# A change to a kernel

A Trainium2 kernel in raw Bass. Each change is traced through the code before it is run; then its result is given, and at the end why.

## The inputs

From the reference program:

~~~python
D_MODEL = 1024
BATCH = 1
SEQ = 256
DEPTH = 2
PLE_DIM = 256
N_EVEN = (DEPTH + 1) // 2
N_ODD = DEPTH // 2
D_FF = 2816
NORM_EPS = 1e-6
LN_EPS = 1e-5
GM_CHUNK = 128
GM_HEADS = 8
GM_HEAD_DIM = 128
GM_WIDTH = GM_HEADS * GM_HEAD_DIM
SSD_HEAD_DIM = 64
SSD_HEADS = 16
SSD_INNER = SSD_HEADS * SSD_HEAD_DIM
SSD_GROUPS = 2
SSD_STATE = 128
SSD_CONV = 4
SSD_CHUNK = 128
SSD_CONV_CH = SSD_INNER + 2 * SSD_GROUPS * SSD_STATE
HYB_IN = 2 * GM_WIDTH + SSD_INNER + SSD_CONV_CH + SSD_HEADS
HYB_OUT = GM_WIDTH + SSD_INNER
MLA_HEADS = 16
MLA_NOPE = 128
MLA_ROPE = 64
MLA_V = 128
MLA_Q_LORA = 256
MLA_KV_LORA = 128
MLA_QK = MLA_NOPE + MLA_ROPE
MLA_IN = MLA_Q_LORA + MLA_KV_LORA + MLA_ROPE
ROPE_BASE = 10000.0
ATTN_BLOCK = 128
kernel_name = "hybrid_gmlp_ssd_mla_macaron"
~~~

The reference program's inputs, by name, type and shape:

~~~text
x: float32 [1, 256, 1024]
p: float32 [2, 1, 256, 256]
positions: int32 [1, 256]
ffn1_pre_g: float32 [2, 1024]
ffn1_w_in: float32 [2, 1024, 5632]
ffn1_w_down: float32 [2, 2816, 1024]
ffn1_post_g: float32 [2, 1024]
mix_pre_g: float32 [2, 1024]
mix_post_g: float32 [2, 1024]
ffn2_pre_g: float32 [2, 1024]
ffn2_w_in: float32 [2, 1024, 5632]
ffn2_w_down: float32 [2, 2816, 1024]
ffn2_post_g: float32 [2, 1024]
ple_pre_g: float32 [2, 1024]
ple_w_gate: float32 [2, 1024, 1024]
ple_w_proj: float32 [2, 256, 1024]
ple_post_g: float32 [2, 1024]
hyb_w_in: float32 [1, 1024, 4624]
gm_ln_g: float32 [1, 1024]
gm_ln_b: float32 [1, 1024]
gm_w_s: float32 [1, 8, 128, 128]
gm_b_s: float32 [1, 8, 128]
ssd_conv_w: float32 [1, 4, 1536]
ssd_conv_b: float32 [1, 1536]
ssd_dt_bias: float32 [1, 16]
ssd_a_log: float32 [1, 16]
ssd_d: float32 [1, 16]
ssd_norm_g: float32 [1, 1024]
hyb_w_out: float32 [1, 2048, 1024]
mla_w_in: float32 [1, 1024, 448]
mla_q_norm_g: float32 [1, 256]
mla_kv_norm_g: float32 [1, 128]
mla_w_uq: float32 [1, 256, 3072]
mla_w_ukv: float32 [1, 128, 4096]
mla_w_out: float32 [1, 2048, 1024]
~~~

## The kernel

This version passes the check below. Parts that the changes do not touch are left out, as marked.

~~~python
from contextlib import ExitStack
import numpy as np
import concourse.bass as bass
from concourse import mybir
D = 1024
SEQ = 256
P = 128
D_FF = 2816
PLE = 256
BANK = 512
UNIT = 2048
RING = 3
KT = D // P
# ... lines 14 to 20 stand in the diff
CONV_CH = 1536
HEADS = 16
NOPE, ROPE, VD = 128, 64, 128
Q_LORA, KV_LORA = 256, 128
SCALE = float((NOPE + ROPE) ** -0.5)
ROPE_BASE = 10000.0
NEG = -1.0e30
STAGES = [("ffn", 0), ("hyb", 0), ("ffn", 1), ("ple", 0), ("ffn", 2), ("mla", 0), ("ffn", 3), ("ple", 1)]
N_UNITS = {"ffn": FFN_UNITS, "hyb": 26, "ple": 5, "mla": 15}
def hybrid_trunk(nc, stages, a, out):
# ... lines 31 to 35 left out
    for s, (kind, _) in enumerate(stages):
        first[s] = n_units
        n_units += N_UNITS[kind]
    NS = len(stages)
    ctx = ExitStack()
    with ctx:
        base = 16512
        at = [base]
        def place(name, shape, dt=f32, offset=None):
            size = int(np.prod(shape[1:])) * (2 if dt == bf16 else 4)
            if offset is None:
                offset = at[0]
                at[0] += (size + 31) // 32 * 32
            return nc.alloc_sbuf_tensor_at(name, shape, dt, offset=offset)
        raw = place("raw", [P, RING, UNIT])
# ... lines 51 to 58 stand in the diff
        h = place("h", [P, 2, D])
        PG = place("PG", [P, D])
        QG = place("QG", [P, D])
        hn_at = at[0]
        hn = place("hn", [P, 2, D])
        junk = place("junk", [P, 2, D])
        ident = place("ident", [P, P])
        zeros = place("zeros", [P, BANK], bf16)
# ... lines 67 to 69 left out
        cmask = place("cmask", [P, 2 * P])
        cosT = place("cosT", [P, 2, ROPE // 2])
        sinT = place("sinT", [P, 2, ROPE // 2])
        mark = place("mark", [P, 8])
        s_at = at[0]
        end = 229344
        sg = place("sg", [P, 2, CHUNK], offset=s_at)
# ... lines 77 to 84 stand in the diff
        p_lo = place("p_lo", [P, 2, SEQ], f32r, offset=c_at + 8192 + 4096)
        PS = ctx.enter_context(nc.psum_tensor("PS", [P, 8, BANK], f32))
        A, B, C, T = 0, 1, 2, 3
        def acc(t):
            return PS[:, 4 + 2 * t:6 + 2 * t, :]
        sems = {}
        def sem(name):
            if name not in sems:
                sems[name] = ctx.enter_context(nc.semaphore(name))
            return sems[name]
# ... lines 95 to 100 stand in the diff
        def link(eng, name, ins):
            chains[name] += 1
            ins.then_inc(sem(name), 1)
            eng.wait_ge(sem(name), chains[name])
        def unit_at(n, k, step):
            return n if k is None else k * step + n
        def load_unit(sp, n, k=None, step=0):
            if n >= RING:
                sp.wait_ge(sem("w_hi"), unit_at(n - RING + 1, k, step))
                sp.wait_ge(sem("w_lo"), unit_at(n - RING + 1, k, step))
            if k is None:
# ... lines 112 to 115 left out
        def split_hi(act, n, k=None, step=0):
            if n >= n_units:
                return
            rounds = 16 * (n // RING + 1)
            act.wait_ge(sem(f"raw{n % RING}"), rounds if k is None else k * (16 * step // RING) + rounds)
            if n >= RING:
                act.wait_ge(sem("w_used"), unit_at(n - RING + 1, k, step))
            act.activation(WH[:, n % RING, :], raw[:, n % RING, :], ACT.Copy).then_inc(sem("w_hi"), 1)
        def split_lo(dve, n, k=None, step=0):
            if n >= n_units:
                return
            dve.wait_ge(sem("w_hi"), unit_at(n + 1, k, step))
            dve.tensor_tensor(WL[:, n % RING, :], raw[:, n % RING, :], WH[:, n % RING, :],
                              ALU.subtract).then_inc(sem("w_lo"), 1)
        def split_lo_half(eng, n, part):
            eng.wait_ge(sem("w_hi"), n + 1)
            cols = slice(part * UNIT // 2, (part + 1) * UNIT // 2)
            return eng.tensor_tensor(WL[:, n % RING, cols], raw[:, n % RING, cols], WH[:, n % RING, cols], ALU.subtract)
        def splitter(eng, split):
            done = [0]
            def split_to(n):
                while done[0] <= n:
                    split(eng, done[0])
                    done[0] += 1
            return done, split_to
        def whole(tile, n):
            return tile[:, n % RING, :]
        def product(pe, out_ap, xh, xl, wh, wl, start, stop):
            pe.matmul(out_ap, xh, wh, start=start, stop=False)
            pe.matmul(out_ap, xl, wh, start=False, stop=False)
            return pe.matmul(out_ap, xh, wl, start=False, stop=stop)
        def tok(t):
            return slice(t * P, (t + 1) * P)
        def split_done(pe, n, k=None, step=0):
            pe.wait_ge(sem("w_lo"), unit_at(n + 1, k, step))
        def lagged(units):
            units = list(units)
            order = [(units[0], 0)]
            for j in range(1, len(units)):
                order += [(units[j], 0), (units[j - 1], 1)]
            return order + [(units[-1], 1)]
        def wide(pe, n, t, bank, xh, xl, kt, start, stop, done=None, k=None, step=0, middle=None):
            split_done(pe, n, k, step)
            wh = whole(WH, n).rearrange("p (k n) -> p k n", k=2)
            wl = whole(WL, n).rearrange("p (k n) -> p k n", k=2)
            for c in range(2):
                if c and middle is not None:
                    middle()
                for q in range(2):
                    ins = product(pe, PS[:, bank + c, :], xh[:, kt + q, tok(t)], xl[:, kt + q, tok(t)],
                                  wh[:, q, c * BANK:(c + 1) * BANK], wl[:, q, c * BANK:(c + 1) * BANK],
                                  start and q == 0, stop and q == 1)
                if (t, c) == (1, 1):
                    ins.then_inc(sem("w_used"), 1)
                elif done:
                    ins.then_inc(sem(done), 1)
        def col(s, t, what):
# ... lines 173 to 179 stand in the diff
            return slice(a_ * BANK, (a_ + 1) * BANK)
        def source(s, t, b):
            n = 2 * t + b
            if stages[s][0] == "ple":
                return gsb[:, t, half(b)], sem("ple_done"), 4 * sum(k == "ple" for k, _ in stages[:s]) + n + 1
            if n == 3:
                return PS[:, 7, :], sem("w_used"), first[s] + N_UNITS[stages[s][0]]
            return PS[:, 4 + n, :], sem("out_done"), 3 * sum(k != "ple" for k, _ in stages[:s]) + n + 1
        def post_square(act, s, t):
            for b in range(2):
                if stages[s][0] == "ple":
                    ple_sigmoid(act, s, t, b)
            for b in range(2):
                src, ready, value = source(s, t, b)
                act.wait_ge(ready, value)
                act.activation(junk[:, t, half(b)], src, ACT.Square, scale=1.0 / 32 / post_factor(s),
                               accum_out=col(s, t, POST_SQ + b)).then_inc(sem("post_sq"), 1)
        def h_ready(eng, s, t, b=1):
            if s:
                eng.wait_ge(sem("h_new"), 4 * (s - 1) + 2 * t + b + 1)
            else:
                eng.wait_ge(sem(f"x_loaded{t}"), 16)
        def pre_square(act, s, t):
            h_ready(act, s, t)
            act.activation(junk[:, t, :], h[:, t, :], ACT.Square, scale=1.0 / 32, accum_out=col(s, t, SQ))\
               .then_inc(sem("pre_sq"), 1)
# ... lines 206 to 211 stand in the diff
            dve.wait_ge(ready, value)
            dve.wait_ge(sem("post_sq"), 4 * s + 2 * t + b + 1)
            if (t, b) == (0, 0):
                dve.wait_ge(sem("pg"), 16 * (s + 1))
            dve.tensor_tensor(hn[:, t, half(b)], src, PG[:, half(b)], ALU.mult).then_inc(sem("post_y"), 1)
# ... lines 217 to 223 stand in the diff
            dve.wait_ge(sem("post_y"), 4 * s + 2 * t + b + 1)
            dve.scalar_tensor_tensor(h[:, t, half(b)], hn[:, t, half(b)], col(s, t, POST_RS), h[:, t, half(b)],
                                     ALU.mult, ALU.add).then_inc(sem("h_new"), 1)
        def behind(dve, s, t):
            if s >= 0:
                if stages[s][0] == "ple":
                    ple_product(dve, s, t, 0)
# ... lines 231 to 247 left out
        def transpose_x(pe, s, t, halves=(0, 1)):
            for a_ in halves:
                pe.wait_ge(sem("hn_done"), 4 * s + 2 * t + a_ + 1)
                for q in range(4):
                    kt = 4 * a_ + q
# ... lines 253 to 255 left out
        def next_x(pe, s):
            if s + 1 < NS:
                return lambda: transpose_x(pe, s + 1, 0)
# ... lines 259 to 264 left out
        def x_high(act, s, t, halves=(0, 1)):
            for a_ in halves:
                act.wait_ge(sem("x_tr"), 4 * s + 2 * t + a_ + 1)
                act.activation(x_half(XH, t, a_), x_psum(s, t, a_), ACT.Copy).then_inc(sem("x_hi"), 1)
# ... lines 269 to 298 left out
        def boundary_dve(dve, s, done, split_to):
# ... lines 300 to 309 left out
            if stages[s][0] != "mla":
                split_to(m + 2)
        def boundary_pool(pool, s):
# ... lines 313 to 316 left out
                return
            for t in range(1 if stages[s][0] == "mla" else 2):
                inverse_rms(pool, s, t)
        def load_gains(pool, s):
            if s:
                pool.wait_ge(sem("post_y"), 4 * s)
            pool.dma_start(PG[:, :], a["post_g"][s, :].partition_broadcast(P)).then_inc(sem("pg"), 16)
# ... lines 324 to 489 stand in the diff
            if s + 1 < NS and stages[s + 1][0] == "mla":
                h_ready(pool, s, 1)
                mla_early(pool)
            if s + 1 < NS and stages[s + 1][0] == "ple":
                h_ready(pool, s, 1)
                pool.dma_start(p_raw[:, :, :], a["p_t"][stages[s + 1][1]].rearrange("(k p) n -> p k n", p=P))\
                    .then_inc(sem("p_loaded"), 16)
        def ple_pe(pe, s):
            i, u = stages[s][1], first[s]
            pe.wait_ge(sem("p_lo"), i + 1)
            for t in range(2):
                pe.wait_ge(sem("post_sq"), 4 * (s - 1) + 2 * t + 2)
                pe.wait_ge(sem("post_y"), 4 * (s - 1) + 2 * t + 2)
                wide(pe, u, t, 4 + 2 * t, p_hi, p_lo, 0, True, True)
            for j, t in [(0, 0), (0, 1), (1, 0), (2, 0), (3, 0), (1, 1), (2, 1), (3, 1)]:
                if j == 0:
                    x_there(pe, s, t, 1)
                wide(pe, u + 1 + j, t, 2 * t, XH, XL, 2 * j, j == 0, j == 3, "ple_gate" if j == 3 else None,
                     middle=(lambda: transpose_x(pe, s, 1)) if (j, t) == (0, 0) else None)
        def ple_sigmoid(act, s, t, b):
# ... lines 510 to 512 left out
            else:
                act.wait_ge(sem("w_used"), first[s] + 5)
            act.wait_ge(sem("pre_rs"), 2 * s + t + 1)
            act.activation(gsb[:, t, half(b)], PS[:, n, :], ACT.Sigmoid, scale=col(s, t, RS)).then_inc(sem("ple_sig"), 1)
        def ple_product(dve, s, t, b):
            n = 2 * t + b
            dve.wait_ge(sem("ple_sig"), 4 * stages[s][1] + n + 1)
# ... lines 520 to 566 left out
        CW, CB, BS = smc(0, 48), smc(48, 12), smc(60, 8)
# ... lines 568 to 593 left out
        def hyb_pe(pe, s):
            u = first[s]
            def gemm(idx, parts=(0, 1)):
# ... lines 597 to 599 left out
                for j, t in order:
# ... lines 601 to 606 left out
                    wh = whole(WH, n).rearrange("p (k n) -> p k n", k=4)
                    wl = whole(WL, n).rearrange("p (k n) -> p k n", k=4)
                    for q in range(4):
                        if (idx, j, t, q) == (0, 1, 0, 3):
                            transpose_x(pe, s, 1, (0,))
                        kt = 4 * j + q
                        ins = product(pe, PS[:, PAIR[idx] + t, :], XH[:, kt, tok(t)], XL[:, kt, tok(t)],
                                      wh[:, q, :], wl[:, q, :], kt == 0, kt == KT - 1)
                    if t == 1:
                        ins.then_inc(sem("w_used"), 1)
# ... lines 617 to 673 left out
            def transpose_out(src, t, done):
# ... lines 675 to 677 left out
                ins.then_inc(sem(done), 1)
            def out_unit(j, t):
# ... lines 680 to 684 left out
                wide(pe, u + 18 + j, t, 4 + 2 * t, CH, CL, 2 * j, j == 0, j == 7, "out_done" if j == 7 else None,
                     middle=next_x(pe, s) if (j, t) == (7, 1) else None)
# ... lines 687 to 772 left out
        def hyb_act(act, s, done, split_to):
            u = first[s]
            def evacuate(idx):
                act.wait_ge(sem("w_used"), u + 2 * idx + 2)
                if idx in XBC:
                    if idx:
                        act.wait_ge(sem("hy_trx"), idx)
                    dst, f = xt[:, :, :], ACT.Copy
                elif idx in Z:
                    dst, f = zs[:, :, (idx - 3) * BANK:(idx - 2) * BANK], ACT.Silu
                elif idx in V:
                    dst, f = vt[:, :, (idx - 5) * BANK:(idx - 4) * BANK], ACT.Gelu_apprx_tanh
                else:
                    if idx == 8:
                        act.wait_ge(sem("hy_trx"), 3)
                    dst, f = ug[:, idx - 7, :, :], ACT.Gelu_apprx_tanh
                if idx == 0:
                    act.wait_ge(sem("pre_rs"), 2 * s + 2)
# ... lines 791 to 793 left out
            def first_tap(j):
# ... lines 795 to 799 left out
                for q in range(4):
                    c = 4 * j + q
                    ins = act.activation(ca[:, q, :], cx[:, c, 0:SEQ], ACT.Identity, bias=CB[:, c:c + 1],
                                         scale=CW[:, 4 * c:4 * c + 1])
                ins.then_inc(sem("hy_t0"), 1)
            def conv_silu(j):
                act.wait_ge(sem("hy_ca"), j + 1)
                act.activation(cx[:, 4 * j:4 * j + 4, 3:3 + SEQ], ca[:, :, :], ACT.Silu).then_inc(sem("hy_conv"), 1)
# ... lines 808 to 810 left out
            def copy_xs(t):
                act.wait_ge(sem("hy_back"), t + 1)
                act.activation(xs[:, t, :], flat_pair(CT), ACT.Copy).then_inc(sem("hy_xs"), 1)
            def out_high(t, base, tr, hi):
                act.wait_ge(sem(tr), t + 1)
                act.activation(CH[:, base:base + 8, tok(t)],
                               pair(CT).rearrange("p a (k n) -> p (a k) n", n=P), ACT.Copy).then_inc(sem(hi), 1)
            split_to(u + 2)
            act.wait_ge(sem("hy_dtw"), 16)
            act.activation(dt_hi[:, :, :], dt_w[:, :, :], ACT.Copy).then_inc(sem("hy_dth"), 1)
# ... lines 821 to 858 left out
            act.activation(Btok[:, :], PS[:, C, 0:2 * P], ACT.Copy).then_inc(sem("hy_bt"), 1)
# ... lines 860 to 877 left out
            act.activation(stT[:, :, :], pair(CT), ACT.Copy).then_inc(sem("hy_stv"), 1)
# ... lines 879 to 883 left out
        def hyb_dve(dve, s, done, split_to):
# ... lines 885 to 887 left out
            def conv_input(j):
                dve.wait_ge(sem("hy_trx"), j + 1)
                dve.tensor_copy(cx[:, 4 * j:4 * j + 4, 3:3 + SEQ], PS[:, CT:CT + 2, :]
                                .rearrange("p a (k n) -> p (a k) n", n=SEQ)).then_inc(sem("hy_cx"), 1)
# ... lines 892 to 951 left out
            def out_low(t, base, hi, lo):
                dve.wait_ge(sem(hi), t + 1)
                dve.tensor_tensor(CL[:, base:base + 8, tok(t)], pair(CT).rearrange("p a (k n) -> p (a k) n", n=P),
                                  CH[:, base:base + 8, tok(t)], ALU.subtract).then_inc(sem(lo), 1)
            def gated(t):
                dve.wait_ge(sem("hy_yd"), 2 * t + 2)
                dve.wait_ge(sem("hy_skip"), t + 1)
                dve.tensor_tensor(xs[:, t, :], flat_pair(P0), xs[:, t, :], ALU.add).then_inc(sem("hy_y"), 1)
# ... lines 960 to 967 left out
            dve.tensor_tensor(dt_lo[:, :, :], dt_w[:, :, :], dt_hi[:, :, :], ALU.subtract).then_inc(sem("hy_dtl"), 1)
# ... lines 969 to 979 left out
            dve.tensor_copy(dtT[:, :], PS[0:HEADS, P1, 0:SEQ]).then_inc(sem("hy_dtc"), 1)
# ... lines 981 to 984 left out
            dve.wait_ge(sem("pre_rs"), 2 * s + 2)
# ... lines 986 to 1010 left out
            dve.tensor_copy(ACS, PS[:, C, 0:48]).then_inc(sem("hy_acv"), 1)
            dve.wait_ge(sem("hy_acv"), 1)
            dve.tensor_tensor(DTE, ACS[:, 32:48], ACS[:, 0:HEADS], ALU.subtract).then_inc(sem("hy_dea"), 1)
# ... lines 1014 to 1026 left out
            dve.tensor_tensor(cbm[:, :, :], PS[:, T, :].rearrange("p (n l) -> p n l", l=P),
                              tri[:, :].unsqueeze(1).broadcast_to([P, 4, P]), ALU.mult).then_inc(sem("hy_cbm"), 1)
# ... lines 1029 to 1078 left out
        def hyb_pool(pool, s):
# ... lines 1080 to 1088 left out
            for c in range(2):
# ... lines 1090 to 1092 left out
                link(pool, "pool_chain", pool.tensor_scalar(RV, MV.rearrange("p (h q) -> p h q", q=2)[:, :, 1], LN_EPS, None,
                                                            ALU.add))
# ... lines 1095 to 1098 left out
                link(pool, "pool_chain", pool.tensor_tensor(vt[:, c, :], vt[:, c, :], gm_g[:, :], ALU.mult))
                pool.tensor_tensor(vt[:, c, :], vt[:, c, :], gm_b[:, :], ALU.add).then_inc(sem("hy_v"), 1)
            pool.wait_ge(sem("w_used"), first[s] + 18)
# ... lines 1102 to 1105 left out
                link(pool, "pool_chain", pool.tensor_scalar(rs, ms, 1.0 / 512, EPS, ALU.mult, ALU.add))
# ... lines 1107 to 1127 left out
        LSQ, LRS = msm[:, 0:4], msm[:, 4:8]
# ... lines 1129 to 1150 left out
        def piece_ready(eng, s, n):
            if PIECES[n][2] is None:
                eng.wait_ge(sem("ml_X"), sum(PIECES[i][2] is None for i in range(n + 1)))
            else:
                eng.wait_ge(sem("w_used"), first[s] + PIECES[n][2] + 1)
        def piece_filled(ins, n):
            ins.then_inc(sem("ml_X" if PIECES[n][2] is None else "w_used"), 1)
        def mla_pe(pe, s):
# ... lines 1159 to 1164 left out
            for j, t in lagged(range(2)):
# ... lines 1166 to 1168 left out
                wh = whole(WH, u + j).rearrange("p (k n) -> p k n", k=4)
                wl = whole(WL, u + j).rearrange("p (k n) -> p k n", k=4)
                x_there(pe, s, t, j)
                for q in range(4):
# ... lines 1173 to 1176 left out
                    kt = 4 * j + q
                    ins = product(pe, PS[:, 2 * t, 0:448], XH[:, kt, tok(t)], XL[:, kt, tok(t)],
                                  wh[:, q, 0:448], wl[:, q, 0:448], kt == 0, kt == KT - 1)
                if t == 1:
                    ins.then_inc(sem("w_used"), 1)
                elif j == 1:
                    ins.then_inc(sem("ml_in"), 1)
            def rope_queries(t):
# ... lines 1185 to 1187 left out
                wh = whole(WH, u + 2).rearrange("p (k n) -> p k n", k=2)
                wl = whole(WL, u + 2).rearrange("p (k n) -> p k n", k=2)
# ... lines 1190 to 1195 left out
            def values(t, part):
# ... lines 1197 to 1199 left out
                for c in range(2):
                    cols = slice((2 * part + c) * BANK, (2 * part + c + 1) * BANK)
# ... lines 1202 to 1204 left out
            def turned(n, unit, kts, h0, base):
                piece_emptied(pe, n)
                split_done(pe, unit)
                wh = whole(WH, unit).rearrange("p (k n) -> p k n", k=kts)
                wl = whole(WL, unit).rearrange("p (k n) -> p k n", k=kts)
# ... lines 1210 to 1239 left out
            def scores(hd):
# ... lines 1241 to 1243 left out
                for t in range(2):
                    n = (t + 1) * P
                    dst = PS[:, hd % 2, t * P:t * P + n]
# ... lines 1247 to 1265 left out
            def out_unit(j, t):
                pe.wait_ge(sem("ml_Olo"), j + 1)
                wide(pe, u + 7 + j, t, 4 + 2 * t, CH, CL, 2 * j, j == 0, j == 7, "out_done" if j == 7 else None,
                     middle=next_x(pe, s) if (j, t) == (7, 1) else None)
# ... lines 1270 to 1298 left out
        def empty(n, op):
            def four(tile, h0):
                return tile[:, h0:h0 + 4, :].rearrange("p (a h) n -> p a (h n)", a=2)
            if n in (V00, V01, V10, V11):
                t, part = n // V10, n % 2 == (0 if n < V10 else 1)
                dst = vv[:, t, part * 1024:(part + 1) * 1024].rearrange("p (a n) -> p a n", a=2)
            elif n < Q0:
                dst = four(kT, 4 * (n - K0))
            elif n in (R0, R1):
                dst = four(qrT, 4 * (n - R0))
            else:
                dst = four(qT, 4 * (Q0, Q1, Q2, Q3).index(n))
            return op(dst, piece_view(n))
        def mla_act(act, s, done, split_to):
            u = first[s]
            split_to(u + 2)
            def latent_squares(t):
                if t == 0:
                    act.wait_ge(sem("ml_in"), 1)
                else:
                    act.wait_ge(sem("w_used"), u + 2)
                act.wait_ge(sem("pre_rs"), 2 * s + t + 1)
                act.activation(junk[:, t, 0:Q_LORA], PS[:, 2 * t, 0:Q_LORA], ACT.Square, scale=col(s, t, RS),
                               accum_out=LSQ[:, t:t + 1])
                act.activation(junk[:, t, Q_LORA:Q_LORA + KV_LORA], PS[:, 2 * t, Q_LORA:Q_LORA + KV_LORA], ACT.Square,
                               scale=col(s, t, RS), accum_out=LSQ[:, 2 + t:3 + t]).then_inc(sem("ml_sq"), 1)
# ... lines 1325 to 1328 left out
            def take(n):
                piece_ready(act, s, n)
                empty(n, lambda dst, src: act.activation(dst, src, ACT.Copy)).then_inc(sem("ml_XA"), 1)
# ... lines 1332 to 1361 left out
            def copy_pT(hd):
# ... lines 1363 to 1365 left out
                act.activation(pT[:, hd % 2, :], PS[:, C, 0:3 * P], ACT.Copy).then_inc(sem("ml_PTe"), 1)
# ... lines 1367 to 1380 left out
        def mla_dve(dve, s, done, split_to):
# ... lines 1382 to 1413 left out
            def latents_low(t):
# ... lines 1415 to 1417 left out
                dve.tensor_copy(krT[:, tok(t)], PS[:, 2 * t + 1, 384:512]).then_inc(sem("ml_krT"), 1)
# ... lines 1419 to 1475 left out
            for j in range(8):
# ... lines 1477 to 1484 left out
                dve.tensor_tensor(CL[:, 2 * j:2 * j + 2, :], PS[:, T, :].rearrange("p (k n) -> p k n", n=SEQ),
                                  CH[:, 2 * j:2 * j + 2, :], ALU.subtract).then_inc(sem("ml_Olo"), 1)
# ... lines 1487 to 1490 left out
        def mla_pool(pool, s):
            for t in range(2):
                pool.wait_ge(sem("ml_sq"), t + 1)
                pool.tensor_scalar(LRS[:, t:t + 1], LSQ[:, t:t + 1], 1.0 / Q_LORA, EPS, ALU.mult, ALU.add)
                link(pool, "pool_chain", pool.tensor_scalar(LRS[:, 2 + t:3 + t], LSQ[:, 2 + t:3 + t], 1.0 / KV_LORA, EPS,
                                                            ALU.mult, ALU.add))
                both = LRS[:, t:t + 3:2]
                link(pool, "pool_chain", pool.tensor_tensor(both, both, nhalf[:, 0:2], ALU.pow))
                pool.tensor_scalar(both, both, col(s, t, RS), None, ALU.mult).then_inc(sem("ml_rs"), 1)
# ... lines 1500 to 1522 left out
        def prelude_act(act):
# ... lines 1524 to 1527 left out
            act.activation(sh[:, :, :], ang[:, :, :], ACT.Sin, scale=0.5).then_inc(sem("rope_sin"), 1)
# ... lines 1529 to 1543 left out
        def prelude_dve_end(dve):
# ... lines 1545 to 1548 left out
            dve.tensor_scalar(cosT[:, :, :], sh[:, :, :], -2.0, 1.0, ALU.mult, ALU.add).then_inc(sem("rope_done"), 1)
# ... lines 1550 to 1556 left out
        def _(sp):
            sp.dma_start(h[:, 0, :], a["x"][tok(0), :]).then_inc(sem("x_loaded0"), 16)
            load_unit(sp, 0)
            load_unit(sp, 1)
            sp.dma_start(h[:, 1, :], a["x"][tok(1), :]).then_inc(sem("x_loaded1"), 16)
# ... lines 1562 to 1569 left out
            for t in range(2):
                for b in range(2):
                    h_ready(sp, NS, t, b)
                    sp.dma_start(out[tok(t), half(b)], h[:, t, half(b)]).then_inc(sem("stored"), 16)
# ... lines 1574 to 1598 left out
        def _(act):
            done, split_to = splitter(act, split_hi)
# ... lines 1601 to 1606 left out
        def _(dve):
            done, split_to = splitter(dve, split_lo)
# ... lines 1609 to 1611 left out
            boundary_dve(dve, NS, done, split_to)
        def idle_products(pe, n):
            for _ in range(n):
                pe.matmul(PS[:, 7, :], zeros[:, 0:P], zeros[:, :], start=True, stop=True)
        @block.tensor
        def _(pe):
            pe.wait_ge(sem("consts"), 1)
            idle_products(pe, 16)
            for s, (kind, _) in enumerate(stages):
                if s == 0 or stages[s - 1][0] == "ple":
                    transpose_x(pe, s, 0)
                if s == 0:
                    idle_products(pe, 4)
                PES[kind](pe, s)
def units_of(w, kts, cols):
    K, N = w.shape
    v = w.reshape(K // (kts * P), kts, P, N // cols, cols)
# ... lines 1629 to 1644 stand in the diff
    z = w_in[:, 2 * GM_W:2 * GM_W + SSD_IN]
    xbc = w_in[:, 2 * GM_W + SSD_IN:2 * GM_W + SSD_IN + CONV_CH]
    return [units_of(c, 4, CHUNK) for c in (xbc, z, v, u)] + [units_of(w_out, 2, D)]
def mla_units(w_in, w_uq, w_ukv, w_out):
    pad = np.zeros((D, BANK - w_in.shape[1]), w_in.dtype)
    q = w_uq.reshape(Q_LORA, HEADS, NOPE + ROPE)
    kv = w_ukv.reshape(KV_LORA, HEADS, NOPE + VD)
    return [units_of(np.concatenate([w_in, pad], axis=1), 4, BANK),
            units_of(q[:, :, NOPE:].reshape(Q_LORA, HEADS * ROPE), 2, D),
            units_of(kv[:, :, NOPE:].reshape(KV_LORA, HEADS * VD), 1, UNIT),
            units_of(kv[:, :, :NOPE].reshape(KV_LORA, HEADS * NOPE), 1, UNIT),
            units_of(q[:, :, :NOPE].reshape(Q_LORA, HEADS * NOPE), 2, D),
            units_of(w_out, 2, D)]
def mixer_arrays(w):
    dt_w = w["hyb_w_in"][0][:, 2 * GM_W + SSD_IN + CONV_CH:]
    conv_w = w["ssd_conv_w"][0].T.reshape(CONV_CH // P, P, 4).transpose(1, 0, 2).reshape(P, -1)
    conv_b = w["ssd_conv_b"][0].reshape(CONV_CH // P, P).T
# ... lines 1662 to 1688 left out
    return np.concatenate(out, axis=0)
# ... lines 1690 to 1716 left out
~~~

## The check

Each version is built for the chip and then run in the instruction-level simulator with its race detector on. The run must end, and the outputs must be finite and agree with the reference within bounds. A version can fail by a data race, a semaphore race, a deadlock, NaN or inf, wrong values, a read of memory that it has not written, or a refusal by the build. The simulator fills memory that was never written with NaN and refuses most reads of bytes that still belong to an earlier tile.

## Change 1, to the kernel above

~~~diff
--- before.py
+++ after.py
@@ -14,7 +14,6 @@
 EPS = 1e-6
 LN_EPS = 1e-5
 CHUNK = 512
-FULL = D_FF // CHUNK
 FFN_UNITS = 33
 GM_W = 1024
 SSD_IN = 1024
@@ -51,8 +50,8 @@
         WH = place("WH", [P, RING, UNIT], f32r)
         WL = place("WL", [P, RING, UNIT], f32r)
         x_at = at[0]
-        XH = place("XH", [P, KT, SEQ], f32r)
-        XL = place("XL", [P, KT, SEQ], f32r)
+        X = place("X", [P, KT, 2, SEQ], f32r)
+        XH, XL = X[:, :, 0, :], X[:, :, 1, :]
         c_at = at[0]
         CH = place("CH", [P, 16, SEQ], f32r)
         CL = place("CL", [P, 16, SEQ], f32r)
@@ -77,8 +76,11 @@
         act_h = place("act_h", [P, 2, CHUNK], offset=s_at + 4096)
         HH = place("HH", [P, 4, SEQ], f32r, offset=c_at)
         HL = place("HL", [P, 4, SEQ], f32r, offset=c_at + 4096)
-        TH = place("TH", [P, 2, SEQ], f32r, offset=s_at + 8192)
-        TL = place("TL", [P, 2, SEQ], f32r, offset=s_at + 8192 + 2048)
+        sgb = place("sgb", [P, 2, SEQ], offset=s_at + 8192)
+        actb = place("actb", [P, 2, SEQ], offset=s_at + 8192 + 2048)
+        rs_row = place("rs_row", [P, SEQ], offset=s_at + 8192 + 4096)
+        BH = place("BH", [P, 4, SEQ], f32r, offset=s_at + 20480)
+        BL = place("BL", [P, 4, SEQ], f32r, offset=s_at + 20480 + 4096)
         gsb = place("gsb", [P, 2, D], offset=s_at + 8192)
         p_raw = place("p_raw", [P, 2, SEQ], offset=c_at + 8192)
         p_hi = place("p_hi", [P, 2, SEQ], f32r, offset=c_at + 8192 + 2048)
@@ -95,6 +97,7 @@
         for name in ("raw0", "raw1", "raw2", "w_hi", "w_lo", "w_used", "x_loaded0", "x_loaded1", "consts", "pg", "qg",
                      "out_done", "ple_done", "post_sq", "post_y", "post_rs", "h_new", "pre_sq", "pre_rs", "hn_done",
                      "x_tr", "x_hi", "x_lo", "gate", "silu", "up", "acted", "h_tr", "h_hi", "h_lo",
+                     "rs_tr", "rs_there", "b_gate", "b_scaled", "b_silu", "b_act", "b_hi", "b_lo",
                      "act_chain", "dve_chain", "pool_chain", "stored"):
             sem(name)
         chains = {"dve_chain": 0, "pool_chain": 0}
@@ -173,7 +176,7 @@
             c = (2 * s + t) * 8 + what
             return stat[:, c:c + 1]
         SQ, RS = 0, 1
-        POST_RS, POST_SQ = 2, 3
+        POST_RS, POST_SQ, POST_EPS = 2, 3, 5
         def post_factor(s):
             return 0.5 if stages[s][0] == "ffn" else 1.0
         def half(a_):
@@ -206,6 +209,9 @@
         def inverse_rms(pool, s, t):
             pool.wait_ge(sem("pre_sq"), 2 * s + t + 1)
             link(pool, "pool_chain", pool.tensor_scalar(col(s, t, RS), col(s, t, SQ), 1.0, EPS, ALU.mult, ALU.add))
+            if stages[s][0] == "ffn":
+                link(pool, "pool_chain", pool.tensor_scalar(col(s, t, POST_EPS), col(s, t, RS),
+                                                            EPS / post_factor(s) ** 2, None, ALU.mult))
             pool.tensor_tensor(col(s, t, RS), col(s, t, RS), nhalf[:, 0:1], ALU.pow).then_inc(sem("pre_rs"), 1)
         def gained(dve, s, t, b):
             src, ready, value = source(s, t, b)
@@ -217,7 +223,8 @@
         def post_inverse_rms(pool, s, t):
             pool.wait_ge(sem("post_sq"), 4 * s + 2 * t + 2)
             link(pool, "pool_chain", pool.tensor_scalar(col(s, t, POST_RS), col(s, t, POST_SQ), col(s, t, POST_SQ + 1),
-                                                        EPS / post_factor(s) ** 2, ALU.add, ALU.add))
+                                                        col(s, t, POST_EPS) if stages[s][0] == "ffn" else EPS,
+                                                        ALU.add, ALU.add))
             pool.tensor_tensor(col(s, t, POST_RS), col(s, t, POST_RS), nhalf[:, 0:1], ALU.pow)\
                 .then_inc(sem("post_rs"), 1)
         def update_h(dve, s, t, b):
@@ -324,166 +331,249 @@
             if s + 1 < NS:
                 pool.wait_ge(sem("hn_done"), 4 * s + 4)
                 pool.dma_start(QG[:, :], a["pre_g"][s + 1, :].partition_broadcast(P)).then_inc(sem("qg"), 16)
-        def ffn_chunk_pe(pe, f, s, g, c, k=None, half=False):
-            def n2(t):
-                v = 12 * f + 2 * c + t + 1
-                return v if k is None else k * 2 + v
-            def n1(d=0):
-                v = 6 * f + c + 1 - d
-                return v if k is None else k + v
-            start = c == 0 and k is None
-            width = CHUNK // 2 if half else CHUNK
-            units = 1 if half else 2
-            per = KT // units
-            pairs = [(j, t) for j in range(2 * units) for t in range(2)]
-            for j, t in lagged(range(4)) if start else pairs:
-                up, part = j // units, j % units
-                if start and (j, t) == (0, 1):
+        SLOTS = 4
+        def ffn_start_pe(pe, f, s, u):
+            for j, t in lagged(range(4)):
+                up, part = j // 2, j % 2
+                if (j, t) == (0, 1):
                     transpose_x(pe, s, 1, (1,))
-                n = g + j
-                split_done(pe, n, k, 6)
-                wh = whole(WH, n).rearrange("p (k n) -> p k n", k=per)
-                wl = whole(WL, n).rearrange("p (k n) -> p k n", k=per)
-                if start and not up:
+                n = u + j
+                split_done(pe, n)
+                wh = whole(WH, n).rearrange("p (k n) -> p k n", k=4)
+                wl = whole(WL, n).rearrange("p (k n) -> p k n", k=4)
+                if not up:
                     x_there(pe, s, t, part)
-                if up and part == 0 and t == 0 and not start:
-                    pe.wait_ge(sem("h_lo"), n1(1))
                 if up and part == 0 and t == 1:
-                    pe.wait_ge(sem("silu"), n2(0))
+                    pe.wait_ge(sem("silu"), 2 * f + 1)
                 bank = (C, A)[t] if up else (A, B)[t]
-                for q in range(per):
-                    if start and (j, t, q) == (1, 0, per - 1):
+                for q in range(4):
+                    if (j, t, q) == (1, 0, 3):
                         transpose_x(pe, s, 1, (0,))
-                    kt = part * per + q
-                    ins = product(pe, PS[:, bank, 0:width], XH[:, kt, tok(t)], XL[:, kt, tok(t)],
+                    kt = part * 4 + q
+                    ins = product(pe, PS[:, bank, :], XH[:, kt, tok(t)], XL[:, kt, tok(t)],
                                   wh[:, q, :], wl[:, q, :], kt == 0, kt == KT - 1)
                 if t == 1:
                     ins.then_inc(sem("w_used"), 1)
-                elif part == units - 1:
+                elif part == 1:
                     ins.then_inc(sem("up" if up else "gate"), 1)
-            return n2, n1
-        def ffn_down_pe(pe, g, j, t, k=None):
-            wide(pe, g + j, t, 4 + 2 * t, HH, HL, 2 * j, False, False, None, k, 6)
-        def ffn_transpose_pe(pe, n2, kts=4):
+        def rs_row_pe(pe, s):
+            pe.wait_ge(sem("pre_rs"), 2 * s + 2)
             for t in range(2):
-                pe.wait_ge(sem("acted"), n2(t))
-            for q in range(kts):
+                ins = pe.matmul(PS[:, 6, tok(t)], col(s, t, RS).broadcast_to([P, P]), ident[:, :], start=True, stop=True)
+            ins.then_inc(sem("rs_tr"), 1)
+        def block_banks(v):
+            return (A, C) if v % 2 == 0 and v > 1 else (B, T)
+        def block_count(f, v, k=None):
+            return unit_at(18 * f + v + 1, k, 4)
+        def ffn_block_pe(pe, f, u, v, n, k=None):
+            gate, up = block_banks(v)
+            split_done(pe, n, k, 6)
+            wh = whole(WH, n).rearrange("p (k n) -> p k n", k=KT)
+            wl = whole(WL, n).rearrange("p (k n) -> p k n", k=KT)
+            for part, bank in enumerate((gate, up)):
+                if v == 0:
+                    pe.wait_ge(sem("silu"), 2 * f + 2)
+                else:
+                    last = 0 if v == 1 else v - 2
+                    pe.wait_ge(sem("b_act" if part else "b_scaled"), block_count(f, last, k))
+                cols = slice(part * P, (part + 1) * P)
+                dst = PS[:, bank, 0:SEQ]
+                twice = PS[:, bank:bank + 1, 0:SEQ].broadcast_to([P, 2, SEQ])
+                for kt in range(KT):
+                    if kt == 0:
+                        pe.matmul(dst, wh[:, kt, cols], XH[:, kt, :], start=True, stop=False)
+                        pe.matmul(dst, wh[:, kt, cols], XL[:, kt, :], start=False, stop=False)
+                    else:
+                        pe.matmul(twice, wh[:, kt, cols], X[:, kt, :, :], start=False, stop=False)
+                    ins = pe.matmul(dst, wl[:, kt, cols], XH[:, kt, :], start=False, stop=kt == KT - 1)
+                ins.then_inc(sem("w_used" if part else "b_gate"), 1)
+        def ffn_down_pe(pe, f, n, d, t, k=None, last=False, middle=None):
+            if d >= 2:
+                pe.wait_ge(sem("b_lo"), block_count(f, 2 * (d - 2) + 1, k))
+            elif (d, t) == (0, 0):
+                pe.wait_ge(sem("h_lo"), f + 1)
+            high, low = (HH, HL) if d < 2 else (BH, BL)
+            wide(pe, n, t, 4 + 2 * t, high, low, 2 * (d % 2), d == 0, last, "out_done" if last else None, k, 6, middle)
+        def ffn_transpose_pe(pe, f):
+            for t in range(2):
+                pe.wait_ge(sem("acted"), 2 * f + t + 1)
+            for q in range(4):
                 for t in range(2):
-                    ins = pe.transpose(PS[:, C + q // 2, (q % 2) * SEQ + t * P:(q % 2) * SEQ + (t + 1) * P],
+                    ins = pe.transpose(PS[:, (A, C)[q // 2], (q % 2) * SEQ + t * P:(q % 2) * SEQ + (t + 1) * P],
                                        act_h[:, t, q * P:(q + 1) * P], ident[:, :])
             ins.then_inc(sem("h_tr"), 1)
         def ffn_pe(pe, s):
             f, u = stages[s][1], first[s]
-            n2, n1 = ffn_chunk_pe(pe, f, s, u, 0)
-            for b in range(4, 8):
-                pe.matmul(PS[:, b, :], zeros[:, 0:P], zeros[:, :], start=True, stop=False)
-            ffn_transpose_pe(pe, n2)
-            with pe.Fori(0, FULL - 1) as k:
-                n2, n1 = ffn_chunk_pe(pe, f, s, u + 4, 1, k)
-                for j in range(2):
+            ffn_start_pe(pe, f, s, u)
+            rs_row_pe(pe, s)
+            ffn_block_pe(pe, f, u, 0, u + 4)
+            ffn_transpose_pe(pe, f)
+            ffn_block_pe(pe, f, u, 1, u + 5)
+            for d in range(2):
+                for t in range(2):
+                    ffn_down_pe(pe, f, u + 6 + d, d, t)
+            with pe.Fori(0, 3) as k:
+                for i in range(2):
+                    n = u + 8 + 3 * i
+                    ffn_block_pe(pe, f, u, 2 + 2 * i, n, k)
+                    ffn_block_pe(pe, f, u, 3 + 2 * i, n + 1, k)
                     for t in range(2):
-                        ffn_down_pe(pe, u + 8, j, t, k)
-                ffn_transpose_pe(pe, n2)
-            g = u + 4 + 6 * (FULL - 1)
-            n2, n1 = ffn_chunk_pe(pe, f, s, g, FULL, half=True)
-            ffn_down_pe(pe, g + 2, 0, 0)
-            ffn_down_pe(pe, g + 2, 1, 0)
-            ffn_transpose_pe(pe, n2, 2)
-            ffn_down_pe(pe, g + 2, 0, 1)
-            pe.wait_ge(sem("h_lo"), n1())
-            wide(pe, g + 4, 0, 4, TH, TL, 0, False, True, "out_done")
-            ffn_down_pe(pe, g + 2, 1, 1)
-            wide(pe, g + 4, 1, 6, TH, TL, 0, False, True, "out_done", middle=next_x(pe, s))
-        def ffn_product_done(eng, name, f, c, t, n, k):
+                        ffn_down_pe(pe, f, n + 2, 2 + i, t, k)
+            n = u + 26
+            ffn_block_pe(pe, f, u, 14, n)
+            ffn_block_pe(pe, f, u, 15, n + 1)
+            for t in range(2):
+                ffn_down_pe(pe, f, n + 2, 8, t)
+            ffn_block_pe(pe, f, u, 16, n + 3)
+            ffn_block_pe(pe, f, u, 17, n + 4)
+            ffn_down_pe(pe, f, n + 5, 9, 0)
+            ffn_down_pe(pe, f, n + 6, 10, 0, last=True)
+            ffn_down_pe(pe, f, n + 5, 9, 1)
+            ffn_down_pe(pe, f, n + 6, 10, 1, last=True, middle=next_x(pe, s))
+        def ffn_product_done(eng, name, f, t, n):
             if t == 0:
-                eng.wait_ge(sem(name), unit_at(6 * f + c + 1, k, 1))
+                eng.wait_ge(sem(name), f + 1)
             else:
-                eng.wait_ge(sem("w_used"), unit_at(n + 1, k, 6))
-        def ffn_silu(act, s, f, c, n, k=None, width=CHUNK):
+                eng.wait_ge(sem("w_used"), n + 1)
+        def ffn_silu(act, s, f, n):
             for t in range(2):
-                v = 12 * f + 2 * c + t + 1
-                ffn_product_done(act, "gate", f, c, t, n, k)
-                if c == 0:
-                    act.wait_ge(sem("pre_rs"), 2 * s + t + 1)
-                if v > 2:
-                    act.wait_ge(sem("acted"), v - 2 if k is None else k * 2 + (v - 2))
-                act.activation(sg[:, t, 0:width], PS[:, (A, B)[t], 0:width], ACT.Silu, scale=col(s, t, RS))\
+                ffn_product_done(act, "gate", f, t, n)
+                act.wait_ge(sem("pre_rs"), 2 * s + t + 1)
+                act.activation(sg[:, t, :], PS[:, (A, B)[t], :], ACT.Silu, scale=col(s, t, RS))\
                    .then_inc(sem("silu"), 1)
-        def h_bank(kts):
-            return PS[:, C:C + (kts + 1) // 2, :]
-        def h_tile(tile, kts):
-            return tile[:, 0:kts, :].rearrange("p (a k) n -> p a (k n)", k=2)
-        def ffn_high(act, f, c, k=None, kts=4, high=HH):
-            v = 6 * f + c + 1
-            act.wait_ge(sem("h_tr"), v if k is None else k + v)
-            act.activation(h_tile(high, kts), h_bank(kts), ACT.Copy).then_inc(sem("h_hi"), 1)
-        def ffn_low(dve, f, c, k=None, kts=4, high=HH, low=HL):
-            v = 6 * f + c + 1
-            dve.wait_ge(sem("h_hi"), v if k is None else k + v)
-            dve.tensor_tensor(h_tile(low, kts), h_bank(kts), h_tile(high, kts), ALU.subtract)\
-               .then_inc(sem("h_lo"), 1)
-        def ffn_mult(dve, s, f, c, n, k=None, width=CHUNK):
+        def ffn_mult(dve, f, n):
             for t in range(2):
-                ffn_product_done(dve, "up", f, c, t, n, k)
-                if c == 0:
-                    dve.wait_ge(sem("silu"), 12 * f + t + 1)
-                if t == 0 and 6 * f + c > 0:
-                    w = 6 * f + c
-                    dve.wait_ge(sem("h_tr"), w if k is None else k + w)
-                dve.scalar_tensor_tensor(act_h[:, t, 0:width], PS[:, (C, A)[t], 0:width], col(s, t, RS),
-                                         sg[:, t, 0:width], ALU.mult, ALU.mult).then_inc(sem("acted"), 1)
+                ffn_product_done(dve, "up", f, t, n)
+                dve.wait_ge(sem("silu"), 2 * f + t + 1)
+                dve.tensor_tensor(act_h[:, t, :], PS[:, (C, A)[t], :], sg[:, t, :], ALU.mult).then_inc(sem("acted"), 1)
+        def h_bank():
+            return PS[:, A:C + 1:2, :]
+        def h_tile(tile):
+            return tile[:, :, :].rearrange("p (a k) n -> p a (k n)", k=2)
+        def ffn_high(act, f):
+            act.wait_ge(sem("h_tr"), f + 1)
+            act.activation(h_tile(HH), h_bank(), ACT.Copy).then_inc(sem("h_hi"), 1)
+        def ffn_low(dve, f):
+            dve.wait_ge(sem("h_hi"), f + 1)
+            dve.tensor_tensor(h_tile(HL), h_bank(), h_tile(HH), ALU.subtract).then_inc(sem("h_lo"), 1)
+        def rs_row_act(act, f):
+            act.wait_ge(sem("rs_tr"), f + 1)
+            act.activation(rs_row[:, :], PS[:, 6, 0:SEQ], ACT.Copy).then_inc(sem("rs_there"), 1)
+        def block_scale(dve, f, v, k=None):
+            dve.wait_ge(sem("b_gate"), block_count(f, v, k))
+            if v == 0:
+                dve.wait_ge(sem("rs_there"), f + 1)
+            dve.tensor_tensor(sgb[:, v % 2, :], PS[:, block_banks(v)[0], 0:SEQ], rs_row[:, :], ALU.mult)\
+               .then_inc(sem("b_scaled"), 1)
+        def block_silu(act, f, v, k=None):
+            act.wait_ge(sem("b_scaled"), block_count(f, v, k))
+            act.activation(sgb[:, v % 2, :], sgb[:, v % 2, :], ACT.Silu).then_inc(sem("b_silu"), 1)
+        def block_mult(dve, f, v, n, k=None):
+            dve.wait_ge(sem("w_used"), unit_at(n + 1, k, 6))
+            dve.wait_ge(sem("b_silu"), block_count(f, v, k))
+            dve.tensor_tensor(actb[:, v % 2, :], PS[:, block_banks(v)[1], 0:SEQ], sgb[:, v % 2, :], ALU.mult)\
+               .then_inc(sem("b_act"), 1)
+        def block_high(act, f, v, k=None):
+            act.wait_ge(sem("b_act"), block_count(f, v, k))
+            act.activation(BH[:, v % SLOTS, :], actb[:, v % 2, :], ACT.Copy).then_inc(sem("b_hi"), 1)
+        def block_low(dve, f, v, k=None):
+            dve.wait_ge(sem("b_hi"), block_count(f, v, k))
+            dve.tensor_tensor(BL[:, v % SLOTS, :], actb[:, v % 2, :], BH[:, v % SLOTS, :], ALU.subtract)\
+               .then_inc(sem("b_lo"), 1)
         def ffn_act(act, s, done, split_to):
             f, u = stages[s][1], first[s]
             split_to(u + 3)
-            ffn_silu(act, s, f, 0, u + 1)
+            ffn_silu(act, s, f, u + 1)
             if s == 0:
                 prelude_act(act)
             split_to(u + 5)
-            ffn_high(act, f, 0)
-            with act.Fori(0, FULL - 1) as k:
-                g = u + 4
-                split_hi(act, g + 2, k, 6)
-                split_hi(act, g + 3, k, 6)
-                ffn_silu(act, s, f, 1, g + 1, k)
-                for j in range(4, 8):
-                    split_hi(act, g + j, k, 6)
-                ffn_high(act, f, 1, k)
-            g = u + 4 + 6 * (FULL - 1)
-            done[0] = g + 2
-            split_to(g + 2)
-            ffn_silu(act, s, f, FULL, g, width=CHUNK // 2)
-            split_to(g + 4)
+            rs_row_act(act, f)
+            split_to(u + 6)
+            block_silu(act, f, 0)
+            ffn_high(act, f)
+            block_high(act, f, 0)
+            split_to(u + 7)
+            block_silu(act, f, 1)
+            block_high(act, f, 1)
+            split_to(u + 10)
+            with act.Fori(0, 3) as k:
+                for i in range(2):
+                    n, v = u + 8 + 3 * i, 2 + 2 * i
+                    block_silu(act, f, v, k)
+                    block_high(act, f, v, k)
+                    split_hi(act, n + 3, k, 6)
+                    block_silu(act, f, v + 1, k)
+                    block_high(act, f, v + 1, k)
+                    split_hi(act, n + 4, k, 6)
+                    split_hi(act, n + 5, k, 6)
+            done[0] = u + 29
+            block_silu(act, f, 14)
+            block_high(act, f, 14)
+            split_to(u + 29)
+            block_silu(act, f, 15)
+            block_high(act, f, 15)
             if s + 1 < NS and stages[s + 1][0] == "ple":
                 act.wait_ge(sem("p_loaded"), 16 * (stages[s + 1][1] + 1))
                 act.activation(p_hi[:, :, :], p_raw[:, :, :], ACT.Copy).then_inc(sem("p_hi"), 1)
-            ffn_high(act, f, FULL, kts=2, high=TH)
-            split_to(g + 5)
+            split_to(u + 31)
+            block_silu(act, f, 16)
+            block_high(act, f, 16)
+            split_to(u + 32)
+            block_silu(act, f, 17)
+            block_high(act, f, 17)
+            split_to(u + 33)
         def ffn_dve(dve, s, done, split_to):
             f, u = stages[s][1], first[s]
             if s == 0:
                 prelude_dve(dve)
             split_to(u + 4)
-            ffn_mult(dve, s, f, 0, u + 3)
+            ffn_mult(dve, f, u + 3)
             split_to(u + 5)
-            ffn_low(dve, f, 0)
             if s == 0:
                 prelude_dve_end(dve)
-            with dve.Fori(0, FULL - 1) as k:
-                g = u + 4
-                for j in range(2, 7):
-                    split_lo(dve, g + j, k, 6)
-                ffn_mult(dve, s, f, 1, g + 3, k)
-                split_lo(dve, g + 7, k, 6)
-                ffn_low(dve, f, 1, k)
-            g = u + 4 + 6 * (FULL - 1)
-            done[0] = g + 2
-            split_to(g + 4)
-            ffn_mult(dve, s, f, FULL, g + 1, width=CHUNK // 2)
+            block_scale(dve, f, 0)
+            split_to(u + 6)
+            block_mult(dve, f, 0, u + 4)
+            ffn_low(dve, f)
+            block_low(dve, f, 0)
+            block_scale(dve, f, 1)
+            split_to(u + 7)
+            block_mult(dve, f, 1, u + 5)
+            block_low(dve, f, 1)
+            split_to(u + 10)
+            with dve.Fori(0, 3) as k:
+                for i in range(2):
+                    n, v = u + 8 + 3 * i, 2 + 2 * i
+                    block_scale(dve, f, v, k)
+                    block_mult(dve, f, v, n, k)
+                    block_low(dve, f, v, k)
+                    block_scale(dve, f, v + 1, k)
+                    split_lo(dve, n + 3, k, 6)
+                    block_mult(dve, f, v + 1, n + 1, k)
+                    block_low(dve, f, v + 1, k)
+                    split_lo(dve, n + 4, k, 6)
+                    split_lo(dve, n + 5, k, 6)
+            done[0] = u + 29
+            block_scale(dve, f, 14)
+            block_mult(dve, f, 14, u + 26)
+            block_low(dve, f, 14)
+            block_scale(dve, f, 15)
+            split_to(u + 29)
+            block_mult(dve, f, 15, u + 27)
+            block_low(dve, f, 15)
+            split_to(u + 30)
             if s + 1 < NS and stages[s + 1][0] == "ple":
                 dve.wait_ge(sem("p_hi"), stages[s + 1][1] + 1)
                 dve.tensor_tensor(p_lo[:, :, :], p_raw[:, :, :], p_hi[:, :, :], ALU.subtract)\
                    .then_inc(sem("p_lo"), 1)
-            ffn_low(dve, f, FULL, kts=2, high=TH, low=TL)
+            split_to(u + 31)
+            block_scale(dve, f, 16)
+            block_mult(dve, f, 16, u + 29)
+            block_low(dve, f, 16)
+            block_scale(dve, f, 17)
+            split_to(u + 32)
+            block_mult(dve, f, 17, u + 30)
+            block_low(dve, f, 17)
         def ffn_pool(pool, s):
             if s + 1 < NS and stages[s + 1][0] == "hyb":
                 hyb_early(pool)
@@ -1629,16 +1719,15 @@
     return v.transpose(3, 0, 2, 1, 4).reshape(-1, P, kts * cols)
 def ffn_units(w_in, w_down):
     gate, up = w_in[:, :D_FF], w_in[:, D_FF:]
-    whole = FULL * CHUNK
     out, down = [], units_of(w_down, 2, D)
-    for c in range(FULL):
-        for w in (gate, up):
-            out.append(units_of(w[:, c * CHUNK:(c + 1) * CHUNK], 4, CHUNK))
-        if c:
-            out.append(down[2 * (c - 1):2 * c])
     for w in (gate, up):
-        out.append(units_of(w[:, whole:], 8, CHUNK // 2))
-    out += [down[2 * (FULL - 1):2 * FULL], down[2 * FULL:]]
+        out.append(units_of(w[:, :CHUNK], 4, CHUNK))
+    both = np.concatenate([gate[:, CHUNK:].reshape(D, -1, 1, P), up[:, CHUNK:].reshape(D, -1, 1, P)], axis=2)
+    blocks = units_of(both.reshape(D, -1), KT, 2 * P)
+    out += [blocks[0:2], down[0:2]]
+    for i in range(1, len(blocks) // 2):
+        out += [blocks[2 * i:2 * i + 2], down[i + 1:i + 2]]
+    out.append(down[len(blocks) // 2 + 1:])
     return out
 def hybrid_units(w_in, w_out):
     u, v = w_in[:, :GM_W], w_in[:, GM_W:2 * GM_W]
~~~

### Trace

1. The hunks, in order.
- `FULL` is removed. `XH`/`XL` become views of one `X` [P, 8, 2, 256] f32r.
- `TH`/`TL` go. `sgb`, `actb`, `rs_row`, `BH`, `BL` are placed after `s_at`. Eight semaphores are added.
- `POST_EPS` = column 5, written in `inverse_rms` and read in `post_inverse_rms`.
- The FFN PE code becomes a 512-column start, a row of rs in bank 6, 18 turned blocks of 128 in banks (B,T)/(A,C), and 11 down units in banks 4 to 7. ACT and DVE follow it.
- `ffn_units` reorders the weights.

2. Host order. The start gives 4 units. `both` has (2816-512)/128 = 18 blocks of 256 columns, and 8*256 = 2048 fills a unit. Then come blocks 0,1, down 0,1, eight triples and down[10:]: 4+2+2+24+1 = 33 = `FFN_UNITS`. PE uses u+4,5 for blocks 0,1 and u+6,7 for d=0,1. The loop takes u+8..u+25, the tail u+26..u+30 plus downs u+28, u+31, u+32. Triple i carries down[i+1], so d=2 sits at u+10, as the loop reads it. In a block, columns 0:128 are gate and 128:256 up, matching `part`.

3. Arithmetic of the missing rs on up. `ffn_mult` and `block_mult` both omit rs, so every d_ff row gives y/rs consistently. The post norm then needs eps/rs² = EPS*(ms+EPS). `POST_EPS` takes column RS before `pow`, through a link, times EPS/0.25; POST_SQ already carries the factor 4. Other stages keep EPS. Columns 3, 4, 5 fit the stride of 8.

4. `rs_row_pe`: stationary rs[k] broadcast over m, moving identity, gives out[m,n] = rs[n]. The second `start=True` clears bank bits, not data, as the Trainium skill's PSUM page says, so the first 128 columns stay. Does bank 6 still hold stage s-1's output? `pre_rs` at 2s+2 follows `pre_sq`, which follows `h_new` 4(s-1)+4, so its readers are finished. Does d=0, t=1 overwrite bank 6 before ACT copies it? d=0 waits `h_lo`; DVE issues `ffn_low` after `block_scale(0)`, which waited `rs_there`. Closed.

5. The zeroing matmuls on banks 4 to 7 are gone. `wide` gets `start` = (d == 0), and only q=0 carries it, in each of four separate banks. No other group uses them until d=10, where q=1 stops. Three `out_done` increments remain: (0,0), (0,1), (1,0).

6. Start banks. Gate is A,B; up is C,A. Block 0 takes B after `silu` 2f+2. The transposed activations go to A and C after both `acted`, and `PS[:, 0:3:2]` reads exactly banks 0 and 2. Block 1 waits `b_scaled` and `b_act` of block 0. Block 2 enters A,C; their last readers are `ffn_high` and `ffn_low`, covered by the `h_lo` wait of d=0 ahead of it. Blocks 3 and 4 wait for blocks 1 and 2, the right owners. In trip k=1, block 6 waits count 18f+1+4 = 18f+5, which is block 4. Block 14 waits block 12, count 18f+13.

7. `BH`/`BL` slots. Block 4 reuses slot 0, read by d=2. PE issues d=2 before block 4, and `block_high(4)` waits `b_act(4)`, after block 4's `w_used`. The skill's TensorE page says matmuls complete in program order, so d=2 is done. Block 16 reuses slot 0 of block 12, read by d=8 ahead of it. RAW: d=2 waits count 2, d=4 (k=1) waits 6, d=8 waits 14, d=9 waits 16, d=10 waits 18. Slot pair 2*(d%2) gives 0,1 for even d and 2,3 for odd d, correct.

8. `sgb` and `actb`, slots v%2. `block_scale(v)` overwrites a value whose ACT writer was covered by `b_silu(v-2)` and whose reader on DVE was covered by `b_hi(v-2)`, itself behind `b_act(v-2)`. `block_mult(v)` overwrites `actb` after `block_low(v-2)`, which waited `b_hi(v-2)`, and its own wait on `b_silu(v)`, behind `b_scaled(v)`, covers `block_low(v-2)`. `block_low` reading the same engine's product is covered by `b_hi`, itself behind `b_act`. Closed.

9. Deadlock before the loop. ACT's u+6 needs unit u+3 used, which the start supplies. DVE scales 0, splits u+6, then needs silu 0; ACT reaches it without DVE's later work. ACT's u+10 needs u+7 used, d=1, which needs only `h_lo` and `w_lo` of u+7. Both exist before DVE starts its own u+8 to u+10.

10. First trip: after block 2 ACT splits u+11 (u+8 used); after block 3, u+12; u+13 needs u+10, d=2, which needs `b_lo` of block 1. Last trip, i=1: n=u+23, the splits reach u+28, and `done[0] = u + 29` agrees. The raw wait adds 32 per trip for two rounds per slot, right.

11. Tail. ACT writes `p_hi` before splitting u+30; DVE splits only through u+30 after ... DVE waits `w_hi` of u+30 before `p_lo`, and ACT reaches it after `p_hi`, needing nothing of `p_lo`. No cycle. u+31 needs d=8, u+32 needs block 16, u+33 needs block 17. d=10 waits `b_lo` of block 17, so banks A to T are drained before `next_x` transposes.

12. Space. From 16512: rings 73728, X 16384, C 32768, h/PG/QG/hn/junk 32768, the printed small tiles about 3100; `s_at` is near 175300 plus the unprinted small tiles. `BL` ends at `s_at`+28672, about 204000 plus those, over 20 KiB below 229344. `gsb` overlaps `sgb`, `actb` and `rs_row`, but its readers finish before `h_new`, hence before `pre_rs` and `rs_tr`. In the other direction the ple sigmoid waits the next stage's `pre_rs`. `HL` ends at c_at+8192, where `p_raw` starts. Whether tiles loaded by `hyb_early`, `mla_early` or the prelude reach s_at+20480 lies in lines left out, as do any aliases at `x_at` and any further use of `FULL`.

13. The output `twice` has step 0 over two, with 512 moving columns X[:, kt, 0], X[:, kt, 1]. Does a doubled address lose one addend? The PSUM page describes accumulation element by element: add where the bit is set. Both writes are plain accumulations, so wh*XH and wh*XL should both land. kt=0 avoids it, since start would overwrite; its first matmul sets all 256 bits. `X` places high and low adjacent, 512 contiguous elements, within one bank of 256 addressed columns. The skill does not say how a repeated address inside one matmul is timed; the code's form depends on streamed order.

14. Operand check: DVE takes one PSUM input per op; Pool only SBUF, with two fp32 pointer scalars; moving width is at most 512. Nothing illegal is visible.

15. Counts, banks, slots and waits close. The riskiest access is the repeated PSUM address of `twice`, carried by the per-element accumulate rule and the separate kt=0 branch; next is the `BH` placement against unprinted tiles. The forecast is a pass.

Verdict before the run: it passes the check (chance of passing: 72 in 100).

### Result

The version was refused by the build.

~~~text
AssertionError: Matmult output 0 (PS): the access pattern [[4096, 128], [0, 2], [1, 256]] ([step, count] pairs, steps in elements) names some elements more than once. No semaphore wait can go between two writes of one instruction, and bass does not define which of them stays (an accumulating DMA loses additions). Name each element once, or split the instruction into several, each waiting for the one before to complete.
  line 1706, in hybrid_trunk: @block.tensor
  line 1715, in _: PES[kind](pe, s)
  line 409, in ffn_pe: ffn_block_pe(pe, f, u, 0, u + 4)
  line 387, in ffn_block_pe: pe.matmul(twice, wh[:, kt, cols], X[:, kt, :, :], start=False, stop=False)
~~~

## Trying a fix

The build refuses the output of `pe.matmul(twice, ...)`. Its pattern `[[4096, 128], [0, 2], [1, 256]]` walks 256 columns of one bank twice, because `twice` broadcasts `PS[:, bank:bank + 1, 0:SEQ]` over a dimension of two with step 0. The moving operand `X[:, kt, :, :]` supplies 512 columns, so each of the 256 elements gets one high and one low addend in one instruction. Step 13 raised the repeat and accepted it. A repair has to name each element once per instruction while summing both addends. Two matmuls into `dst`, as `kt == 0` already does, supply that. Separate columns would instead need a later sum of two PSUM inputs, which a VectorE instruction cannot take. No other printed output repeats an element; the broadcast in `rs_row_pe` is an input.

~~~diff
--- before.py
+++ after.py
@@ -379,11 +379,7 @@
                 cols = slice(part * P, (part + 1) * P)
                 dst = PS[:, bank, 0:SEQ]
-                twice = PS[:, bank:bank + 1, 0:SEQ].broadcast_to([P, 2, SEQ])
                 for kt in range(KT):
-                    if kt == 0:
-                        pe.matmul(dst, wh[:, kt, cols], XH[:, kt, :], start=True, stop=False)
-                        pe.matmul(dst, wh[:, kt, cols], XL[:, kt, :], start=False, stop=False)
-                    else:
-                        pe.matmul(twice, wh[:, kt, cols], X[:, kt, :, :], start=False, stop=False)
+                    pe.matmul(dst, wh[:, kt, cols], XH[:, kt, :], start=kt == 0, stop=False)
+                    pe.matmul(dst, wh[:, kt, cols], XL[:, kt, :], start=False, stop=False)
                     ins = pe.matmul(dst, wl[:, kt, cols], XH[:, kt, :], start=False, stop=kt == KT - 1)
                 ins.then_inc(sem("w_used" if part else "b_gate"), 1)
~~~

Each matmul of a block now names 256 distinct columns, and only the first of each part carries `start`. The three products per `kt` accumulate in queue order, and no wait, increment or unit count moves. The remaining risk is what the refusal hid: the rest of the PE program was never built, and the run has yet to test the slot counts, the `rs_row` matmuls and the placement of `BH` against unprinted tiles. The printed counts close, so a pass is favoured. Chance of passing: 80 in 100.

The patched version passed the check.

The run confirms that the repeated output was the only fault the check found in this version; the patched version was not run on a chip. The patch cures it, giving up the 512-column matmul and with it the printed use of the interleaved `X`. "would instead need a later sum of two PSUM inputs" is false: one reduction can read both halves as a single PSUM input, or one half can first be copied to SBUF.

## Why change 1 failed

The deciding rule is in the build's message: an instruction's output may name each element only once. It concerns writes inside one instruction, so the rule of the Trainium skill's PSUM page on adding where the bit is set, which describes what successive matmuls do, does not license the operand. Before the change, the FFN's `product` calls wrote slices such as `PS[:, bank, 0:width]`, and the high and low terms went out as separate matmuls.

On a chip. The build refuses this version, so no program exists and nothing reaches a chip.

The trace in hindsight. Step 13 reached the right operand and closed it wrongly, with "Both writes are plain accumulations, so wh*XH and wh*XL should both land". The page's rule concerns what a matmul adds to a PSUM element. The step stretched it to two writes of one element by the same instruction, and then admitted that "the code's form depends on streamed order". That left the suspicion open.

The printed code was enough to form the test: a step of 0 with count 2 in a destination. The Trainium skill's DMA page lists such a destination as unsafe for a DMA, because no wait can go between two writes of one DMA, and with accumulate-add additions are lost. That is not a matmul rule, but it was a reason to doubt.

Step 14 repeats the error with "Nothing illegal is visible"; it checked widths and memories, not output patterns. Step 15 ranks the repeated address as the riskiest access, yet again lets the per-element accumulate rule carry it to a forecast of a pass. Steps 2, 6 and 7, on units, banks and slots, hold. The `BH`/`BL` placement that step 15 ranked as the next risk stands unchanged in the patched version, which passed.

To carry over. When a change gives a matmul a new output view, write out its [step, count] pairs and see that no element is named more than once. A broadcast dimension, with a step of 0 and a count above 1, is the plain case, and this build refuses it. Rules about accumulation between matmuls do not justify repeated writes within one.
